# A change to a kernel

A Trainium2 kernel in raw Bass. Each change is traced through the code before it is run; then its result is given, and at the end why.

## The inputs

From the reference program:

~~~python
D_MODEL = 1024
BATCH = 1
SEQ = 256
DEPTH = 2
HEAD_DIM = 64
ROPE_DIM = HEAD_DIM // 4
ROPE_THETA = 500000.0
NORM_EPS = 1e-6
Q_BLOCK = 128
SCALE = HEAD_DIM ** -0.5
NEG = -1e30
FORCE = 1e9
NSA_HEADS = 5
CMP_BLOCK = 32
CMP_STRIDE = 16
CMP_HIDDEN = 128
SLC_BLOCK = 64
SLC_TOPN = 16
WIN = 512
DSA_HEADS = 5
IDX_HEADS = 8
IDX_DIM = 32
IDX_ROPE_DIM = IDX_DIM // 4
DSA_TOPK_MAX = 256
DIL_PAIRS = ((128, 1), (512, 4), (2048, 16))
DIL_HEADS_PER_GROUP = 2
DIL_HEADS = len(DIL_PAIRS) * DIL_HEADS_PER_GROUP
DIL_KEYS = DIL_PAIRS[0][0] // DIL_PAIRS[0][1] + 1
D_MIX = (NSA_HEADS + DSA_HEADS + DIL_HEADS) * HEAD_DIM
D_FF = 2816
CONV_WIDTH = 3
IN_SPLITS = (
    NSA_HEADS * HEAD_DIM,
    HEAD_DIM, HEAD_DIM,
    HEAD_DIM, HEAD_DIM,
    HEAD_DIM, HEAD_DIM,
    3 * NSA_HEADS,
    DSA_HEADS * HEAD_DIM, HEAD_DIM, HEAD_DIM,
    IDX_HEADS * IDX_DIM, IDX_DIM, IDX_HEADS,
    DIL_HEADS * HEAD_DIM, DIL_HEADS * HEAD_DIM, DIL_HEADS * HEAD_DIM,
)
DEPTH_2 = 1
def setup_inputs(seed=0):
    out = dict(first_inputs(seed))
    for name, value in second_inputs(seed + 1).items():
        if name != "x":
            out[name + "_2"] = value
    return out
def setup_inputs(seed=0):
    import zlib
    import numpy as np
    out = dict(_drawn_inputs(seed))
    spreads = {}
    factors = {'cmp_pos': 4.847,
     'conv_b': 3.905,
     'lru_b_a_2': 64.0,
     'lru_b_x_2': 52.181,
     'hgrn_norm_2': 3.982,
     'lru_conv_b_2': 4.097}
    for name, (base, spread) in spreads.items():
        noise = np.random.default_rng([zlib.crc32(name.encode()), seed]).standard_normal(out[name].shape)
        drawn = base * np.exp(spread * noise) if base else spread * noise
        out[name] = jnp.asarray(drawn.astype(out[name].dtype))
    for name, factor in factors.items():
        out[name] = (out[name] * factor).astype(out[name].dtype)
    return out
~~~

## The kernel

This version passes the check below. Parts that the changes do not touch are left out, as marked.

~~~python
from contextlib import ExitStack
from itertools import zip_longest
import numpy as np
import concourse.bass as bass
from concourse import mybir
F32 = mybir.dt.float32
F32R = mybir.dt.float32r
BF16 = mybir.dt.bfloat16
ALU = mybir.AluOpType
ACT = mybir.ActivationFunctionType
AX = mybir.AxisListType
D = 1024
L = 256
# ... lines 14 to 29 left out
def second_layout():
    at, n = {}, 0
    for name, w in (("lp", 8), ("lcw", 8), ("lcb", 2), ("psc", 2),
# ... lines 33 to 56 left out
def stream_plan():
    plan = []
    for l in range(2):
# ... lines 60 to 65 left out
        for j in range(11):
            plan += [("f", l, "up", j, 0, CH), ("f", l, "up", 11 + j, 0, CH)]
# ... lines 68 to 80 left out
    for j in range(16):
        plan.append(("f", 2, "up", j, 0, CH))
# ... lines 83 to 104 left out
    def wait_ge(self, sem, value):
        if self.seen.get(sem.name, 0) < value:
            self.e.wait_ge(sem, value)
            self.seen[sem.name] = value
# ... lines 109 to 113 left out
def program(nc, wst, prm, msk, prm2, gains, lvl, xt, x, out):
    ctx = ExitStack()
    with ctx:
# ... lines 117 to 121 left out
        tile_at = {entry[1:5]: m for m, entry in enumerate(plan)}
# ... lines 123 to 130 left out
        hb2 = sb("hb2", [128, 8, 2, L], F32R)
# ... lines 132 to 180 left out
        norm_of = {n: nscr[i % 2] for i, n in enumerate(
            [("n1", 0), ("n2", 0), ("n1", 1), ("n2", 1), "final", ("mp", 2), "post1", ("lp", 2), "post2"])}
# ... lines 183 to 252 left out
        (hi, squares, diag, hh_done, proj0, qk_a, gate_exp, relu, tanh_h, exped, pt_a, last_v, ce_turned, mix_hh, act,
         ff_low, ff_cc, ff_tanh, gh_done, gated, normed_a) = act_all = signals(
            SQ, "hi squares diag hh_done proj0 qk_a gate_exp relu tanh_h exped pt_a last_v ce_turned mix_hh act "
# ... lines 256 to 363 left out
        TURNB = {"n1": ((2, 3), (4, 5)), "n2": ((2, 3), (6, 7)), "mp": ((2, 3), (0, 1)), "lp": ((2, 3), (4, 5))}
# ... lines 365 to 368 left out
        def stream_ready(n, t, h):
# ... lines 370 to 372 left out
            if name == "lp":
# ... lines 374 to 392 left out
        def tensor_program(e):
# ... lines 394 to 425 left out
            def tokens_half(m, t, bank, k0, first, last, ready, high_first=None, between=None,
# ... lines 427 to 432 left out
                for k in ks:
                    high, low = source(k0 + k)
# ... lines 435 to 438 left out
                    e.matmul(o, high[:, s], wh[:, k, :], start=first and k == 0, stop=False)
                    mm = e.matmul(o, high[:, s], wl[:, k, :], start=False, stop=False)
# ... lines 441 to 452 left out
                    for t in range(2):
                        s, o = slice(128 * t, 128 * t + 128), PB[banks[t]][:, :]
                        bank_free(banks[t])
                        for k in (2 * pair, 2 * pair + 1):
                            q.wait_ge(*(hi[m] if k == 3 else hi["quarter", k]))
                            q.wait_ge(*ready[k])
                            e.matmul(o, hh[:, k, s], wh[:, k, :], start=k == 0, stop=False)
                            e.matmul(o, hl[:, k, s], wh[:, k, :], start=False, stop=False)
                for t in range(2):
                    s, o = slice(128 * t, 128 * t + 128), PB[banks[t]][:, :]
                    for k in range(4):
                        q.wait_ge(*(lo_v[m] if k == 3 else lo_v["quarter", k]))
                        mm = e.matmul(o, hh[:, k, s], wl[:, k, :], start=False, stop=False)
                    mm.then_inc(*(used(m) if t else half_used(m)))
            def weights_high_first(m, bank, k0, pieces, ready):
                wh, wl = (w.rearrange("p (k c) -> p k c", k=4) for w in parts(m))
                o = PB[bank][:, :]
                for k in range(4):
                    q.wait_ge(*pieces[k // 2])
                    q.wait_ge(*ready[k0 + k])
                    e.matmul(o, hh[:, k0 + k, 0:128], wh[:, k, :], start=False, stop=False)
                    e.matmul(o, hl[:, k0 + k, 0:128], wh[:, k, :], start=False, stop=False)
                q.wait_ge(*lo_of(m)[m])
                for k in range(4):
                    mm = e.matmul(o, hh[:, k0 + k, 0:128], wl[:, k, :], start=False, stop=k == 3)
                mm.then_inc(*half_used(m))
            def by_tokens(m, banks, k0, first, last, ready, **source):
                for t in range(2):
                    tokens_half(m, t, banks[t], k0, first, last, ready, **source)
            def features(m, bank, j, k0, k1, ready):
                wh, wl = (w.rearrange("p (k c) -> p k c", k=8) for w in parts(m))
                if k0 == 0 and j == 0:
                    weights_ready(m)
                    bank_free(bank)
                o = PB[bank][:, j * L:j * L + L]
                s = slice(j * 128, j * 128 + 128)
                for k in range(k0, k1):
                    q.wait_ge(*ready[k])
                    e.matmul(o, wh[:, k, s], hh[:, k, :], start=k == 0, stop=False)
                    e.matmul(o, wh[:, k, s], hl[:, k, :], start=False, stop=False)
                    mm = e.matmul(o, wl[:, k, s], hh[:, k, :], start=False, stop=k == 7)
                if k1 == 8:
                    mm.then_inc(*(used(m) if j else half_used(m)))
            def features_high_first(m, bank, ready, high):
                wh, wl = (w.rearrange("p (k c) -> p k c", k=8) for w in parts(m))
                weights_ready(m)
                bank_free(bank)
                o = PB[bank][:, 0:L]
                for k in range(8):
                    q.wait_ge(*high[k // 2])
                    e.matmul(o, wh[:, k, 0:128], hh[:, k, :], start=k == 0, stop=False)
                    e.matmul(o, wl[:, k, 0:128], hh[:, k, :], start=False, stop=False)
                for k in range(8):
                    q.wait_ge(*ready[k])
                    mm = e.matmul(o, wh[:, k, 0:128], hl[:, k, :], start=False, stop=k == 7)
                mm.then_inc(*half_used(m))
            def by_features(m, bank, ready):
                for j in range(2):
                    features(m, bank, j, 0, 8, ready)
            def wide_features(m, bank, j, k0, k1, ready):
                wh, wl = (w.rearrange("p (k c) -> p k c", k=8) for w in parts(m))
                if k0 == 0:
                    if j == 0:
                        weights_ready(m)
                    bank_free(bank)
                s = slice(j * 128, j * 128 + 128)
                both, high = PB[bank][:, :], PB[bank][:, 0:L]
                for k in range(k0, min(k1, 7)):
                    q.wait_ge(*ready[k])
                    e.matmul(both, wh[:, k, s], hb2[:, k, :, :].rearrange("p i q -> p (i q)"), start=k == 0, stop=False)
                    e.matmul(high, wl[:, k, s], hh[:, k, :], start=False, stop=False)
                if k1 == 8:
                    q.wait_ge(*ready[7])
                    e.matmul(high, wl[:, 7, s], hh[:, 7, :], start=False, stop=False)
                    mm = e.matmul(both, wh[:, 7, s], hb2[:, 7, :, :].rearrange("p i q -> p (i q)"), start=False, stop=True)
                    mm.then_inc(*(used(m) if j else half_used(m)))
            def wide_by_k(m, banks, ready, high):
                behind = 2
                wh, wl = (w.rearrange("p (k c) -> p k c", k=8) for w in parts(m))
                blocks = [(slice(j * 128, j * 128 + 128), PB[banks[j]]) for j in range(2)]
                weights_ready(m)
                for i in range(8 + behind):
                    if i < 8:
                        q.wait_ge(*high[i // 2])
                        for s, b in blocks:
                            e.matmul(b[:, 0:L], wl[:, i, s], hh[:, i, :], start=False, stop=False)
                    k = i - behind
                    if k >= 0:
                        q.wait_ge(*ready[k])
                        for j, (s, b) in enumerate(blocks):
                            mm = e.matmul(b[:, :], wh[:, k, s], hb2[:, k, :, :].rearrange("p i q -> p (i q)"), start=False,
                                          stop=k == 7)
                            if k == 7:
                                mm.then_inc(*(used(m) if j else half_used(m)))
            def wide(m, banks, ready):
                wh, wl = (w.rearrange("p (k c) -> p k c", k=8) for w in parts(m))
                blocks = [(slice(j * 128, j * 128 + 128), PB[banks[j]]) for j in range(2)]
                q.wait_ge(*hi[m])
                for (s, b), bank in zip(blocks, banks):
                    bank_free(bank)
                    for k in range(7):
                        q.wait_ge(*ready[k])
                        e.matmul(b[:, :], wh[:, k, s], hb2[:, k, :, :].rearrange("p i q -> p (i q)"), start=k == 0, stop=False)
                q.wait_ge(*ready[7])
                q.wait_ge(*lo_of(m)[m])
                for s, b in blocks:
                    for k in range(8):
                        e.matmul(b[:, 0:L], wl[:, k, s], hh[:, k, :], start=False, stop=False)
                for j, (s, b) in enumerate(blocks):
                    mm = e.matmul(b[:, :], wh[:, 7, s], hb2[:, 7, :, :].rearrange("p i q -> p (i q)"), start=False, stop=True)
                    mm.then_inc(*(used(m) if j else half_used(m)))
            def down(m, j, last):
                wh, wl = (w.rearrange("p (k c) -> p k c", k=2) for w in parts(m))
                weights_ready(m)
                q.wait_ge(*gl_done[m])
                if j == 0:
                    for b in range(4, 8):
                        bank_free(b)
                for t in range(2):
                    s = slice(128 * t, 128 * t + 128)
                    for k in range(2):
                        ah, al = gh[:, j % 2, k, s], gl[:, j % 2, k, s]
                        for n in range(2):
                            o = PB[DOWNB[t, n]][:, :]
                            c = slice(512 * n, 512 * n + 512)
                            e.matmul(o, ah, wh[:, k, c], start=j == 0 and k == 0, stop=False)
                            e.matmul(o, ah, wl[:, k, c], start=False, stop=False)
                            mm = e.matmul(o, al, wh[:, k, c], start=False, stop=last and k == 1)
                    mm.then_inc(*(used(m) if t else half_used(m)))
            def down_quarter(l, t, n):
                j = LAST_DOWN[l]
                m = tile_at[l, "down", j, 0]
                wh, wl = (w.rearrange("p (k c) -> p k c", k=2) for w in parts(m))
                weights_ready(m)
                q.wait_ge(*gl_done[m])
                s, c, o = slice(128 * t, 128 * t + 128), slice(512 * n, 512 * n + 512), PB[DOWNB[t, n]][:, :]
                for k in range(2):
                    e.matmul(o, gh[:, j % 2, k, s], wh[:, k, c], start=False, stop=False)
                    e.matmul(o, gh[:, j % 2, k, s], wl[:, k, c], start=False, stop=False)
                    mm = e.matmul(o, gl[:, j % 2, k, s], wh[:, k, c], start=False, stop=k == 1)
                mm.then_inc(*(used(m) if t and n else half_used(m, t, n)))
                if l < 2:
                    free[DOWNB[t, n]] = x_new[("down", l), t, n]
            def spread_scales(n, bank):
                l = n[1]
                q.wait_ge(*ones_set[min(l, 1)])
                bank_free(bank)
                for t in range(2):
                    q.wait_ge(*diag[n, t])
                    mm = e.matmul(PB[bank][:, 128 * t:128 * t + 128], ones, PT[:, 0, 128 * t:128 * t + 128], start=True, stop=True)
                mm.then_inc(*spread(l))
                free[bank] = dve[l, "spread"]
            def layer(l):
                n1 = [hl_done[("n1", l), k] for k in range(8)]
                if l == 0:
                    keep_warm(5, 3)
                def project(b, k, banks):
                    by_tokens(tile_at[l, "in", b, k], banks, 4 * k, k == 0, k == 1, n1)
                    if k:
                        free[banks[0]], free[banks[1]] = proj(l, b, 0), proj(l, b, 1)
                def evicted(b):
                    q.wait_ge(*proj(l, b, 0))
                    q.wait_ge(*proj(l, b, 1))
                def transposed(first, last):
                    q.wait_ge(s_ident, 16)
                    for n in range(first, last + 1):
                        b = PAIRB[n]
# ... lines 620 to 653 left out
                if l:
                    tokens_half(first, 0, 0, 0, True, False, n1, [hh_done[("n1", l), b] for b in range(4)])
# ... lines 656 to 682 left out
                a0, u0 = tile_at[l, "up", 0, 0], tile_at[l, "up", 11, 0]
# ... lines 684 to 693 left out
                for j in range(11):
                    if j:
                        wide(tile_at[l, "up", j, 0], (0, 1), n2)
                        wide(tile_at[l, "up", 11 + j, 0], (2, 3), n2)
# ... lines 698 to 912 left out
            def second_block():
                n = ("mp", 2)
                raw_high, raw_low = [hh_done[n, b] for b in range(4)], [hl_done[n, k] for k in range(8)]
                high, mp = [hh_done["in", b] for b in range(4)], [hl_done["in", k] for k in range(8)]
# ... lines 917 to 927 left out
                features_high_first(first, 6, mp, high)
# ... lines 929 to 1003 left out
                    bank_free(6 + i)
                    for f in range(2):
                        mm = e.matmul(PB[6 + i][:, 256 * f:256 * f + 256], wm[:, f, :], xc[:, f, :], start=True, stop=True)
                    mm.then_inc(*mm_small(name))
                    free[6 + i] = act[name]
                proj(7, 3, dve["conv out"])
                proj(8, 0, act["conv in"])
                proj(9, 1, dve["conv prod"])
                def pool_mixed():
                    pw = par2("pw").rearrange("p (f c) -> p f c", f=2)
                    q.wait_ge(*dve["pool diff"])
                    bank_free(6)
                    for f in range(2):
                        mm = e.matmul(PB[6][:, 256 * f:256 * f + 256], pw[:, f, :], s2[:, f, :], start=True, stop=True)
                    mm.then_inc(*mm_small("pool"))
                    free[6] = act["pool out"]
                def gate(n, qq):
                    half, c = divmod(qq, 2)
                    banks = [gate_bank(n, half, t) for t in range(2)]
                    by_tokens(tile_at[2, "gate", BRANCHES[n], qq], banks, 4 * c, c == 0, c == 1, mp)
                    if c:
                        for t in range(2):
                            free[banks[t]] = gated[n, half, t]
                def branch(n, half):
                    m = branch_tile(n, half)
                    c = 0 if n else 1024 * half
                    wh, wl = (w[:, c:c + 1024].rearrange("p (k c) -> p k c", k=2) for w in parts(m))
                    weights_ready(m)
                    q.wait_ge(*gl_done["y", n])
                    for t in range(2):
                        b, s = branch_bank(n, half, t), slice(128 * t, 128 * t + 128)
                        bank_free(b)
                        for kk in range(2):
                            e.matmul(PB[b][:, :], gh[:, n % 2, kk, s], wh[:, kk, :], start=kk == 0, stop=False)
                            e.matmul(PB[b][:, :], gh[:, n % 2, kk, s], wl[:, kk, :], start=False, stop=False)
                            mm = e.matmul(PB[b][:, :], gl[:, n % 2, kk, s], wh[:, kk, :], start=False, stop=kk == 1)
                        signal, key = branch_summed(n, half, t)
                        mm.then_inc(*signal(*key))
                        free[b] = b_used[n, half, t]
                def merged_turned(half):
                    for t in range(2):
                        q.wait_ge(*b_used[3, half, t, "sum"])
                        for i in range(4):
                            b, c = MERGEB[half][i // 2], 512 * half + 128 * i
                            if t == 0 and i % 2 == 0:
                                bank_free(b)
                            mm = e.transpose(PB[b][:, i % 2 * L + 128 * t:i % 2 * L + 128 * t + 128], MT[:, t, c:c + 128], ident)
                            if t and i % 2:
                                mm.then_inc(*mm_small("merged", 2 * half + i // 2))
                                free[b] = b_used["merged", 2 * half + i // 2]
                for n in range(4):
                    for half in range(2):
                        for qq in gates_of(n == 0, half):
                            gate(n, qq)
                            if n == 0 and qq == 0:
                                pool_mixed()
                            if deep:
                                step = deep.pop(0)
                                if step:
                                    step()
                            if n == 3 and qq == 2:
                                merged_turned(0)
                        branch(n, half)
                merged = [b_used["merged", k // 2] for k in range(8)]
                for k in range(2):
                    for n in range(2):
                        by_tokens(tile_at[2, "out", n, k], (4 + n, 6 + n), 4 * k, k == 0, k == 1, merged,
                                  source=lambda f: tuple(v[:, f % 2, :] for v in merged_at(f // 2)))
                        if k == n == 0:
                            merged_turned(1)
                for (t, n), b in DOWNB.items():
                    free[b] = b_used["post1", t, n]
                lp = [hl_done[("lp", 2), k] for k in range(8)]
                turn_half(("lp", 2), 0, 0)
                turn_half(("lp", 2), 1, 0)
                cleared(0, 1)
                turn_half(("lp", 2), 0, 1)
                turn_half(("lp", 2), 1, 1)
                for j in range(16):
                    b = 2 * (j % 2)
# ... lines 1084 to 1090 stand in the diff
                for t in range(2):
                    for n in range(2):
                        down_quarter(2, t, n)
            layer(0)
            layer(1)
            second_block()
        def scalar_program(e):
            q = SQ
            def split(m):
                if m is None:
                    return
                w = plan[m][5]
                q.wait_ge(*landed(m))
                if slot_before(m) is not None:
                    q.wait_ge(*used[slot_before(m)])
                e.activation(whi[:, split_slot(m), 0:w], raw[:, m % RAW, 0:w], ACT.Copy).then_inc(*hi(m))
            def ahead(*tile):
                split(two_on(*tile))
            def square(n, t, h):
                q.wait_ge(*stream_ready(n, t, h))
                e.activation(squared(n, t, h), X[:, t, 512 * h:512 * h + 512], ACT.Square, scale=1.0 / 32,
                             accum_out=norm_of[n][:, 2 * t + h:2 * t + h + 1]).then_inc(*squares(n, t, h))
            def square_half(n, h):
                for t in range(2):
                    square(n, t, h)
            def high_half(n, h, gain):
                q.wait_ge(s_prm, 16)
                for b in (2 * h, 2 * h + 1):
                    q.wait_ge(*turned[n, b])
                    for i in range(2):
# ... lines 1121 to 1127 stand in the diff
                    q.wait_ge(*powed[n, t])
                    e.activation(PT[:, 0, 128 * t:128 * t + 128], ident, ACT.Copy,
                                 scale=norm_of[n][:, 6 + t:7 + t]).then_inc(*diag(n, t))
            def layer(l):
                def project(b, t, bank):
                    c0, w = BLOCKS[b]
                    q.wait_ge(*(used if t else half_used)[tile_at[l, "in", b, 1]])
                    q.wait_ge(*powed[("n1", l), t])
                    e.activation(P[:, t, c0:c0 + w], PB[bank][:, 0:w], ACT.Copy,
                                 scale=norm_of["n1", l][:, 6 + t:7 + t]).then_inc(*proj0(l, b, t))
                def transposed(n):
                    b = PAIRB[n]
                    q.wait_ge(*mm_qk[l, n])
                    for i, (c, w, scale, copies) in enumerate(turn_pairs[n]):
                        for slot, r0, r1, rows in copies:
                            a = e.activation(QT[r1:r1 + rows, slot, :], PB[b][r0:r0 + rows, i * L:i * L + L], ACT.Copy,
                                             scale=scale)
                    a.then_inc(*qk_a(l, n))
                def indexer(t):
                    n = 128 * (t + 1)
                    q.wait_ge(*mm_idx[l, t])
                    for h in range(4):
                        if h >= 2:
                            q.wait_ge(*scored[l, t, h - 2])
                        elif t == 0:
                            q.wait_ge(*scored[l, 1, h + 2])
                        e.activation(rl[:, h % 2, 0:2 * n], PB[4 + h][:, 0:2 * n], ACT.Relu,
                                     scale=0.0625).then_inc(*relu(l, t, h))
                def high_laid(h):
                    q.wait_ge(s_first, 16)
                    q.wait_ge(s_xt[h], 16)
                    for b in (2 * h, 2 * h + 1):
                        for k in (2 * b, 2 * b + 1):
                            a = e.activation(hh[:, k, :], scaled[:, k, :], ACT.Copy, scale=par("n10")[:, k:k + 1])
                        a.then_inc(*hh_done(("n1", 0), b))
                def split_halves(m):
                    for c in range(0, CH, 1024):
                        q.wait_ge(*(landed(m) if c or m > 1 else (s_half[m], 16)))
                        e.activation(whi[:, m, c:c + 1024], raw[:, m, c:c + 1024],
                                     ACT.Copy).then_inc(*(hi(m) if c else hi("half", m)))
                if l == 0:
                    high_laid(0)
                    for k in range(4):
                        s = slice(512 * k, 512 * k + 512)
                        q.wait_ge(*(landed(0) if k >= 2 else (s_half[0], 16)))
                        e.activation(whi[:, 0, s], raw[:, 0, s], ACT.Copy).then_inc(*(hi(0) if k == 3 else hi("quarter", k)))
                    high_laid(1)
                    split_halves(1)
                    split_halves(2)
                    q.wait_ge(*hl_done[("n1", 0), 7])
                    for t, h in ((0, 0), (0, 1), (1, 0)):
                        square(("n1", 0), t, h)
                    project(0, 0, 0)
                    ahead(l, "in", 0, 1)
                else:
                    ahead(0, "down", 10, 0)
                    square_half(("n1", 1), 0)
                    high_half(("n1", 1), 0, par("n11"))
                    square_half(("n1", 1), 1)
                    high_half(("n1", 1), 1, par("n11"))
                    ahead(l, "in", 0, 0)
                    ahead(l, "in", 0, 1)
                    project(0, 0, 0)
                for t in range(2):
                    q.wait_ge(*proj(l, 0, t))
                e.activation(gs, P[:, :, C_G:C_G + 15], ACT.Exp, scale=-1.0).then_inc(*gate_exp(l))
                ahead(l, "in", 1, 0)
                transposed(1)
                transposed(3)
                ahead(l, "in", 1, 1)
                project(1, 0, 2)
                indexer(1)
                ahead(l, "in", 4, 0)
                transposed(5)
                indexer(0)
                ahead(l, "in", 4, 1)
                project(4, 0, 0)
                transposed(7)
                attention(l, transposed, project)
                ahead(l, "out", 0, 1)
# ... lines 1208 to 1219 left out
                for j in range(11):
                    ahead(l, "up", j, 0)
                    for i in range(2):
                        q.wait_ge(*(used if i else half_used)[tile_at[l, "up", j, 0]])
# ... lines 1224 to 1226 left out
                    ahead(l, "up", 11 + j, 0)
# ... lines 1228 to 1236 left out
                    for i in range(2):
                        q.wait_ge(*(used if i else half_used)[tile_at[l, "up", 11 + j, 0]])
# ... lines 1239 to 1362 left out
            def second_block():
# ... lines 1364 to 1372 left out
                for b in range(4):
                    q.wait_ge(*dve["scaled", b])
                    q.wait_ge(*used[tile_at[2, "tok", 0, b // 2]])
                    e.activation(hh[:, 2 * b:2 * b + 2, :], scaled[:, 2 * b:2 * b + 2, :], ACT.Copy).then_inc(*hh_done("in", b))
# ... lines 1377 to 1486 left out
                def merged_high(half):
                    for b in (2 * half, 2 * half + 1):
                        q.wait_ge(*mm_small["merged", b])
                        e.activation(merged_at(b)[0], halves(MERGEB[half][b % 2]), ACT.Copy,
                                     scale=0.5).then_inc(*hh_done("merged", b))
# ... lines 1492 to 1497 left out
                                going = next(deep, "end") != "end"
                            if n == 0 and qq == 0:
                                q.wait_ge(*mm_small["pool"])
                                q.wait_ge(*dve["pool diff"])
                                for f in range(2):
                                    a = e.activation(s4[:, f, :], PB[6][:, 256 * f:256 * f + 256], ACT.Copy,
                                                     scale=psc[:, f:f + 1])
                                a.then_inc(*act("pool out"))
                                q.wait_ge(*q.prev)
                                keep_y(1, s4)
                            if n == 3 and qq == 3:
                                merged_high(0)
                            for t in range(2) if qq % 2 else ():
                                q.wait_ge(*(used if t else half_used)[tile_at[2, "gate", k, qq]])
                                if n >= 2:
                                    q.wait_ge(*(b_used[0, qq // 2, t] if n == 2 else b_used[1, qq // 2, t, "sum"]))
                                e.activation(GT[:, n % 2, t, 512 * (qq // 2):512 * (qq // 2) + 512],
                                             PB[gate_bank(n, qq // 2, t)][:, :], ACT.Tanh,
                                             scale=0.5).then_inc(*gated(n, qq // 2, t))
                            if (n, qq) == (1, 3):
                                going = next(deep, "end") != "end"
                        if n or half:
                            ahead(2, "branch", k, half if n else 0)
                        if n == 1 and half:
                            q.wait_ge(*dve["lru out"])
                            keep_y(2, th[:, :, :])
                ahead(2, "out", 0, 0)
                merged_high(1)
                ahead(2, "out", 1, 0)
                ahead(2, "out", 0, 1)
                summed_by = lambda t, n: (used if t else half_used)[tile_at[2, "out", n, 1]]
                post_square("post1", 0, 0, summed_by)
                post_square("post1", 1, 0, summed_by)
                ahead(2, "out", 1, 1)
                post_square("post1", 0, 1, summed_by)
                post_square("post1", 1, 1, summed_by)
                n = ("lp", 2)
                high_half(n, 0, par2("lp"))
                high_half(n, 1, par2("lp"))
                for j in range(16):
                    ahead(2, "up", j, 0)
                    if j == 0:
                        square_half(n, 0)
                        square_half(n, 1)
                    z = (cc, th)[j % 2][:, :, :]
                    q.wait_ge(*ff_glu[2, j])
                    if j >= 2:
                        q.wait_ge(*used[tile_at[2, "down", j - 2, 0]])
                    e.activation(gh[:, j % 2, :, :], z, ACT.Copy).then_inc(*gh_done(tile_at[2, "down", j, 0]))
                    if j:
                        ahead(2, "down", j - 1, 0)
                ahead(2, "down", 15, 0)
                for t in range(2):
                    for c in range(2):
                        post_square("post2", t, c, lambda t, n: last_down(2, t, n))
            q.wait_ge(*dve["half"])
            e.activation(nscr[1], half, ACT.Copy).then_inc(*act("first"))
            layer(0)
            layer(1)
            second_block()
        def vector_program(e):
            q = VQ
            def split(m):
                if m is None or on_pool(m):
                    return
                w = plan[m][5]
                q.wait_ge(*hi[m])
                if slot_before(m) is not None:
                    q.wait_ge(*used[slot_before(m)])
                e.tensor_tensor(wlo[:, split_slot(m), 0:w], raw[:, m % RAW, 0:w], whi[:, split_slot(m), 0:w].bitcast(F32),
                                ALU.subtract).then_inc(*lo_v(m))
            def ahead(*tile):
                split(two_on(*tile))
            def mean(n, t):
                z = norm_of[n]
                e.scalar_tensor_tensor(z[:, 4 + t:5 + t], z[:, 2 * t:2 * t + 1], 1e-6, z[:, 2 * t + 1:2 * t + 2], ALU.add,
                                       ALU.add).then_inc(*mean_sq(n, t))
            def means(n):
                for t in range(2):
                    for h in range(2):
# ... lines 1578 to 1584 stand in the diff
                                           hh[:, k, :].bitcast(F32), ALU.mult, ALU.subtract).then_inc(*hl_done(n, k))
            def low_half(n, h, gain):
                low_part(n, 2 * h, gain)
                low_part(n, 2 * h + 1, gain)
            def summed(l, j, i, dst):
                if l < 2:
                    q.wait_ge(*ff_low[l, j, i])
                    e.tensor_tensor(dst, PB[i][:, 0:L], dst, ALU.add).then_inc(*ff_sum(l, j, i))
                    return
                q.wait_ge(*(used if i else half_used)[tile_at[l, "up", j, 0]])
                e.tensor_reduce(dst, PB[2 * (j % 2) + i][:, :].rearrange("p (h q) -> p q h", h=2), AX.X,
                                ALU.add).then_inc(*ff_sum(l, j, i))
            def add_out(l, t, n):
                m, xs = tile_at[l, "out", n, 1], X[:, t, 512 * n:512 * n + 512]
                q.wait_ge(*(used if t else half_used)[m])
                e.tensor_tensor(xs, xs, PB[OUTB[t, n]][:, :], ALU.add).then_inc(*x_new(("out", l), t, n))
            def add_down(l, t, n):
                xs = X[:, t, 512 * n:512 * n + 512]
                q.wait_ge(*last_down(l, t, n))
                q.wait_ge(*powed[("n2", l), t])
                e.scalar_tensor_tensor(xs, PB[DOWNB[t, n]][:, :], norm_of["n2", l][:, 6 + t:7 + t], xs, ALU.mult,
                                       ALU.add).then_inc(*x_new(("down", l), t, n))
            def decay():
                lam = par("lam")
                ab, z, z2, p, sp = lam6
                q.wait_ge(*act["lam"])
                e.tensor_scalar(z2, z, 2.0, None, ALU.add).then_inc(*dve())
                q.wait_ge(*q.prev)
                e.reciprocal(z2, z2).then_inc(*dve())
                q.wait_ge(*q.prev)
                e.tensor_tensor(z, z, z2, ALU.mult).then_inc(*dve())
                q.wait_ge(*q.prev)
                e.tensor_tensor(z2, z, z, ALU.mult).then_inc(*dve())
                q.wait_ge(*q.prev)
                e.tensor_scalar(p, z2, 1.0 / 19, 1.0 / 17, ALU.mult, ALU.add).then_inc(*dve())
                for n in (15, 13, 11, 9, 7, 5, 3, 1):
                    q.wait_ge(*q.prev)
                    e.tensor_tensor(p, p, z2, ALU.mult).then_inc(*dve())
                    q.wait_ge(*q.prev)
                    e.tensor_scalar(p, p, 1.0 / n, None, ALU.add).then_inc(*dve())
                q.wait_ge(*q.prev)
                e.scalar_tensor_tensor(p, p, 2.0, z, ALU.mult, ALU.mult).then_inc(*dve())
                q.wait_ge(*q.prev)
                e.tensor_scalar(ab, lam, -1.0, 0.0, ALU.mult, ALU.max).then_inc(*dve())
                q.wait_ge(*q.prev)
                e.tensor_tensor(sp, ab, p, ALU.add).then_inc(*dve())
                q.wait_ge(*q.prev)
                e.tensor_scalar(sp, sp, -4.0, None, ALU.mult)
                e.tensor_scalar(hb[:, 0:2], par("lba"), 0.5, None, ALU.mult)
                e.tensor_scalar(hb[:, 2:4], par("lbx"), 0.5, None, ALU.mult).then_inc(*dve("half biases"))
            def layer(l):
                def project(b, bank):
                    c0, w = BLOCKS[b]
                    q.wait_ge(*used[tile_at[l, "in", b, 1]])
                    q.wait_ge(*powed[("n1", l), 1])
                    e.tensor_scalar(P[:, 1, c0:c0 + w], PB[bank][:, 0:w], norm_of["n1", l][:, 7:8], None,
                                    ALU.mult).then_inc(*proj1(l, b))
                def transposed(n):
                    b = PAIRB[n]
                    q.wait_ge(*mm_qk[l, n])
                    for i, (c, w, scale, copies) in enumerate(turn_pairs[n]):
                        for slot, r0, r1, rows in copies:
                            v = e.tensor_scalar(QT[r1:r1 + rows, slot, :], PB[b][r0:r0 + rows, i * L:i * L + L], scale, None,
                                                ALU.mult)
                    v.then_inc(*qk_v(l, n))
                def indexer(t):
                    n = 128 * (t + 1)
                    for h in range(4):
                        q.wait_ge(*relu[l, t, h])
                        for i in range(2):
                            wc = P[:, t, C_IW + h + 4 * i:C_IW + h + 4 * i + 1]
                            src = rl[:, h % 2, i * n:i * n + n]
                            if h or i:
                                q.wait_ge(*q.prev)
                            if h + i == 0:
                                v = e.tensor_scalar(sc[:, t, 0:n], src, wc, None, ALU.mult)
                            else:
                                v = e.scalar_tensor_tensor(sc[:, t, 0:n], src, wc, sc[:, t, 0:n], ALU.mult, ALU.add)
                            v.then_inc(*(scored(l, t, h) if i else dve()))
                    q.wait_ge(*q.prev)
# ... lines 1665 to 1687 left out
                def low_laid(h):
                    for b in (2 * h, 2 * h + 1):
                        q.wait_ge(*hh_done[n1, b])
# ... lines 1691 to 1883 left out
                for j in range(11):
                    ahead(l, "up", j, 0)
# ... lines 1886 to 1894 left out
                    ahead(l, "up", 11 + j, 0)
# ... lines 1896 to 1923 left out
            def attention(l):
# ... lines 1925 to 1984 left out
                def mixed(b):
                    high, low = mixed_at(b)
                    q.wait_ge(*mix_hh[l, b])
                    e.tensor_tensor(low, PB[4 + b][:, :].rearrange("p (k q) -> p k q", k=2), high.bitcast(F32),
# ... lines 1989 to 2013 left out
            def second_block():
# ... lines 2015 to 2057 left out
                for b in range(4):
                    q.wait_ge(*dve["scaled", b])
                    q.wait_ge(*hh_done["in", b])
# ... lines 2061 to 2257 left out
                def merged_low(half):
                    for b in (2 * half, 2 * half + 1):
                        high, low = merged_at(b)
                        q.wait_ge(*hh_done["merged", b])
                        e.scalar_tensor_tensor(low, halves(MERGEB[half][b % 2]), 0.5, high.bitcast(F32), ALU.mult,
# ... lines 2263 to 2307 left out
                n = ("lp", 2)
                low_half(n, 0, par2("lp"))
                low_half(n, 1, par2("lp"))
                ahead(2, "out", 1, 1)
                zl = norm_of[n]
                for j in range(16):
                    ahead(2, "up", j, 0)
                    if j == 1:
# ... lines 2316 to 2320 left out
                        v.then_inc(*dve("lp"))
# ... lines 2322 to 2332 left out
                for t in range(2):
                    post_gain("post2", t, 0, 48)
                    q.wait_ge(*squares["post2", t, 1])
                    q.wait_ge(*dve["lp"])
# ... lines 2337 to 2411 left out
        def sync_program(e):
# ... lines 2413 to 2440 left out
            second = tile_at[1, "up", 2, 0]
            outer = tiles_before(tile_at[2, "out", 0, 0])
            ffn = tiles_before(tile_at[2, "up", 0, 0])
            for m in range(RAW, NT):
                if m == RAW:
                    e.dma_start(mskt[:, :, :], msk).then_inc(s_msk, 16)
                if m == tile_at[0, "up", 0, 0]:
# ... lines 2448 to 2473 left out
def second_weights(inputs, name, j, k):
# ... lines 2475 to 2488 left out
    if name == "up":
        return w["w_up"][:, 256 * j:256 * j + 256].reshape(8, 128, 256)
    return w["w_down"][256 * j:256 * j + 256].reshape(2, 128, 1024)
def lay_weights(inputs, plan):
# ... lines 2493 to 2511 left out
    for m, (_, l, name, j, k, w) in enumerate(plan):
# ... lines 2513 to 2522 left out
        elif name == "up":
# ... lines 2524 to 2573 left out
def lay_second(inputs):
# ... lines 2575 to 2580 left out
    put("lp", g["norm_mlp_pre"].reshape(8, 128).T)
# ... lines 2582 to 2621 left out
~~~

## The check

Each version is built for the chip and then run in the instruction-level simulator with its race detector on. The run must end, and the outputs must be finite and agree with the reference within bounds. A version can fail by a data race, a semaphore race, a deadlock, NaN or inf, wrong values, a read of memory that it has not written, or a refusal by the build. The simulator fills memory that was never written with NaN and refuses most reads of bytes that still belong to an earlier tile.

## Change 1, to the kernel above

~~~diff
--- before.py
+++ after.py
@@ -1084,7 +1084,7 @@
                     if j:
                         wide(tile_at[2, "up", j, 0], (b, b + 1), lp)
                     else:
-                        wide_by_k(tile_at[2, "up", 0, 0], (0, 1), lp, [hh_done[("lp", 2), b] for b in range(4)])
+                        wide_by_k(tile_at[2, "up", 0, 0], (0, 1), lp, [hh_done[("lp", 2), "column", k] for k in range(8)])
                     free[b], free[b + 1] = ff_sum[2, j, 0], ff_sum[2, j, 1]
                     if j:
                         down(tile_at[2, "down", j - 1, 0], j - 1, False)
@@ -1121,7 +1121,10 @@
                         k = 2 * b + i
                         a = e.activation(hh[:, k, :], PB[TURNB[n[0]][h][b % 2]][:, i * L:i * L + L], ACT.Copy,
                                          scale=gain[:, k:k + 1])
-                    a.then_inc(*hh_done(n, b))
+                        if n[0] == "lp":
+                            a.then_inc(*hh_done(n, "column", k))
+                    if n[0] != "lp":
+                        a.then_inc(*hh_done(n, b))
             def diagonal(n):
                 q.wait_ge(s_ident, 16)
                 for t in range(2):
@@ -1578,7 +1581,7 @@
                         q.wait_ge(*squares[n, t, h])
                     mean(n, t)
             def low_part(n, b, gain):
-                q.wait_ge(*hh_done[n, b])
+                q.wait_ge(*(hh_done[n, "column", 2 * b + 1] if n[0] == "lp" else hh_done[n, b]))
                 for i in range(2):
                     k = 2 * b + i
                     e.scalar_tensor_tensor(hl[:, k, :], PB[TURNB[n[0]][b // 2][b % 2]][:, i * L:i * L + L], gain[:, k:k + 1],
~~~

### Trace

1. Hunks in order.
   - Hunk 1, TensorE, `second_block`: the `high` argument of `wide_by_k` for tile (2, "up", 0, 0) goes from four keys (b = 0..3) to eight "column" keys (k = 0..7). Banks 0 and 1; reads `hh`.
   - Hunk 2, ScalarE, `high_half`: for "lp" the increment of `hh_done` moves inside the `i` loop, one per column, under `(n, "column", k)`. Other norms keep one increment per pair.
   - Hunk 3, VectorE, `low_part`: for "lp" the wait becomes column 2b+1.

2. Producer, hunk 2. `high_half(n, 0, par2("lp"))` runs b = 0, 1 and k = 0, 1, 2, 3; `high_half(n, 1, ...)` runs k = 4, 5, 6, 7. Each k writes `hh[:, k, :]` from `PB[TURNB["lp"][h][b % 2]]` and increments once: eight increments, eight distinct keys. For "n1", "n2" and "mp", the `if n[0] != "lp"` line keeps the old increment after the inner loop, on the second activation. Operands are unchanged and legal. This hunk closes.

3. Does hunk 3 wait long enough? For b = 0 it needs column 1, for b = 3 column 7. `low_part` reads `hh[:, 2b, :]` and `hh[:, 2b+1, :]`. The Trainium skill, on PSUM, states that the ScalarE queue is strict FIFO, and the semaphore update fires at completion. Column 2b+1 is the later of the pair, so its count stands above column 2b's. `hl_done[("lp", 2), k]` thus implies columns up to 2·(k // 2)+1. Closed.

4. Consumer, hunk 1. The body of `wide_by_k` is not touched: `q.wait_ge(*high[i // 2])`, then `e.matmul(b[:, 0:L], wl[:, i, s], hh[:, i, :], ...)`. With the old list of four, `i // 2` picked the pair holding column i. Now it indexes a list of eight single columns:
   - i = 0: waits column 0, reads `hh[:, 0, :]`. Covered.
   - i = 1: waits column 0, reads column 1.
   - i = 2: waits column 1, reads column 2.
   - i = 4: waits column 2, reads column 4.
   - i = 7: waits column 3, reads column 7.
   Entries 4..7 of the list are never used. Is the missing order supplied by some other wait?

5. First candidate: `q.wait_ge(*ready[k])` with k = i − 2, issued after trip i's `wl` matmuls. Before the reads of trip i, the latest is `ready[i − 3]`.
   - i = 1 and i = 2: none issued yet.
   - i = 4: `ready[1]`, implying columns 0 and 1 (step 3). Column 4 is not implied.
   - i = 5: `ready[2]`, implying column 3. Not 5.
   - i = 7: `ready[4]`, implying column 5. Not 7.
   So these waits do not close it.

6. Second candidate: `weights_ready(m)`, whose body is left out. By name it needs the high and low splits of this tile. ScalarE splits tiles through `ahead`, two on. Start-up confirms the step: tiles 0, 1 and 2 are split by hand, then `ahead(l, "in", 0, 1)` follows. In the order ScalarE prints, "out" (0,0), (1,0), (0,1), (1,1), "up" 0, two on from "out" (0,1) is "up" 0. That call stands before `high_half`. On VectorE the printed `ahead(2, "out", 1, 1)` after `low_half` then concerns "up" 1. VectorE's or the pool's own split of "up" 0 is in left-out lines, but a split reads `raw` and `whi`, not `hh`. No printed line makes it follow column 4.

7. Third candidate: `cleared(0, 1)` and the transposes. `cleared` is issued before `turn_half(("lp", 2), 0, 1)`. ScalarE's columns 4..7 wait on `turned[n, b]` for b = 2, 3, which follow those transposes, so nothing waited on in `cleared` can come after columns 4..7 without deadlock. After the transposes, TensorE goes straight into `wide_by_k`. The transposes precede the ScalarE writes; they do not follow them. Columns 4, 5, 6 and 7 thus remain unordered against TensorE's reads whatever `cleared` holds.

8. What is read? `hh` already holds earlier columns (the writes behind `hh_done("in", b)` cover all eight), so the bytes are written and finite. TensorE's read of `hh[:, 4, :]` and ScalarE's write of `hh[:, 4, :]` touch the same SBUF bytes on two engines with no semaphore path between. The architecture page of the Trainium skill states that engines run in parallel and synchronise only through semaphores. A stale read would also give a wrong `wl` term, small beside the `wh` product.

9. Remaining places. The second half of `wide_by_k` waits `ready[k]` before reading `hb2[:, k]`, unchanged. Later `wide` calls wait all of `ready`, hence every column. No wait names a removed "lp" pair key in printed lines; all waits still have increments, and no printed cycle appears.

10. Weighing. The halved index makes the `wl` matmuls from i = 1 read ahead of their columns, and for columns 4..7 no printed path restores order. The race exists on every schedule as a lack of ordering; wrong values depend on timing and come after. Forecast: the race detector reports `hh` between ScalarE's `high_half` and TensorE's `wide_by_k`.

Verdict before the run: it fails with a data race (chance of passing: 3 in 100).

### Result

The version failed with a data race.

~~~text
RaceCondition: Single-core race (core 0)
READ(hb2) without proper synchronization with prior op WRITE(hb2) which is Activation instruction #671, but this READ is only synchronized with Activation instructions through #670.
Prior Instruction I-7553 : ACT Activation out=[dt.float32r@hb2_set+512:[[4096, 128], [1, 256]]] in=[dt.float32@pb2_set+256:[[512, 128], [1, 256]], 0, dt.float32@PQ_set+1:[[10880, 128], [1, 1]], 0] func=ActivationFunctionType.Copy  update:S[hh_done]++1
Current Instruction I-5225 :  PE Matmult out=[dt.float32@pb0_set:[[512, 128], [1, 256]]] in=[dt.float32r@hb2_set+512:[[4096, 128], [1, 256]], dt.float32r@wlo_set+2304:[[6144, 128], [1, 128]]] start_tensor_calc=False stop_tensor_calc=False tile_size=(128, 128) tile_position=(0, 0) 
~~~

## Trying a fix

Step 4 found this fault at i = 1. ScalarE #671 writes column 1 (`hb2_set+512`, bank 2 offset 256, gain +1); TensorE reads it through `wlo_set+2304` having waited only for #670, column 0. The wait must scale its index to the list's length.

~~~diff
--- before.py
+++ after.py
@@ -534,5 +534,5 @@
                 for i in range(8 + behind):
                     if i < 8:
-                        q.wait_ge(*high[i // 2])
+                        q.wait_ge(*high[i * len(high) // 8])
                         for s, b in blocks:
                             e.matmul(b[:, 0:L], wl[:, i, s], hh[:, i, :], start=False, stop=False)
~~~

With eight entries the index is i, so trip i waits for column i before reading it. With four entries it is still i // 2, so any caller in left-out lines keeps its pair waits. ScalarE needs nothing from these matmuls to write the columns, so no cycle is expected. The remaining risk is a left-out consumer of an old "lp" pair key, or a count that the four added increments disturb; both look small. Chance of passing: 92 in 100.

The patched version passed the check.

The run confirms that waiting for column i closes the race, with hunks 2 and 3 kept; the patched version was not run on a chip. The patch cures the fault and gives up no printed part of the change. "The wait must scale its index" is too strong: the printed call passes eight entries, for which the index is simply i. Scaling only serves four-entry callers, a guess at left-out lines that no run tested alone.

## Why change 1 failed

The rule comes from the message and the code: a read on another engine needs a wait that covers the write. Before change 1 the halved index gave just that, because each of the four entries was signalled after both columns of its pair. A chip is at risk too: the architecture page of the Trainium skill says that engines synchronise only through semaphores, and a stale column would enter the `wl` product.

The trace in hindsight. Step 4 decided it, and step 5 correctly finds no `ready` wait issued by then. The last `ready` wait before trip i is `ready[i − 3]`, and the recount of trips 4, 5 and 7 holds.

Steps 6 and 7 concern left-out bodies: `weights_ready`, `cleared` and `two_on`. The message settles that none of them orders the column 1 read. Steps 7 and 10 rested their proof on columns 4 to 7, a safer argument, while the report came earlier, on column 1. The patched version passed with the wait index alone changed, so no left-out consumer of a removed pair key stopped it. The wrong values that steps 8 and 10 expect were not seen, because the checker stopped at the race.

To carry over. When a change makes a list of signals finer, from one per pair to one per column, recheck every index into that list inside the functions that receive it, and for each trip compare the column waited for with the column read.
